# One layer: attention with gated convolution, then product-key expert lookup

A Trainium2 kernel in raw Bass, and a series of changes to it. Each change is traced through the code, then its result is given.

The kernel takes five 128-token tiles through a layer in two passes, tiles 0 and 1 and then tiles 2 to 4. `plan()` writes one item list (norm, projections, heads, convolution taps, output projection, queries, picks); PE walks it in its own queue, and ScalarE and VectorE walk a list `vector_items` in theirs. PE multiplies `hT` and `mixT` by weights that SP loads into a two-slot `wbuf`; ScalarE does the exponentials and many PSUM copies, and VectorE does the adds, products, taps and top-16 search. PSUM banks 0 to 5 serve the trunk stages in turn, and banks 6 and 7 hold the expert sum `y_ps`. Every order across engines comes from counted semaphores, with `fence` waits between stages.

## The inputs

The reference program's inputs, by name, type and shape:

~~~text
x_prompt: float32 [1, 512, 1024]
x_sample: float32 [8, 16, 1024]
cache_k: float32 [1, 8, 8, 512, 64]
cache_v: float32 [1, 8, 8, 512, 64]
state_conv: float32 [1, 8, 30, 512]
norm1_g: float32 [1, 1024]
w_in: float32 [1, 1024, 2560]
q_norm_g: float32 [1, 64]
k_norm_g: float32 [1, 64]
conv_w: float32 [1, 31, 512]
conv_b: float32 [1, 512]
conv_ln_g: float32 [1, 512]
conv_ln_b: float32 [1, 512]
w_out: float32 [1, 1024, 1024]
norm2_g: float32 [1, 1024]
peer_wq: float32 [1, 1024, 2048]
peer_keys: float32 [1, 2, 128, 128]
peer_u: float32 [1, 16384, 1024]
peer_v: float32 [1, 16384, 1024]
~~~

## The kernel

This version passes the check below. Parts that the changes do not touch are left out, as marked.

~~~python
from contextlib import ExitStack
import concourse.bass as bass
from concourse import mybir
F32 = mybir.dt.float32
BF16 = mybir.dt.bfloat16
U32 = mybir.dt.uint32
ALU = mybir.AluOpType
ACT = mybir.ActivationFunctionType
AX_X = mybir.AxisListType.X
P = 128
D = 1024
DC = D // P
SEQ = 512
DEC_B, DEC_T = 8, 16
PAST = 512
HEADS, HD = 8, 64
AW = HEADS * HD
CC = AW // P
TAPS = 31
HIST = TAPS - 1
EPS = 1e-6
KR = PAST // P
PH, PK = 8, 16
NKEY = 128
UNITS = 2 * PH
PICKS = PH * PK
GRP = 4
NGRP = PICKS // GRP
NEG = -3.0e38
MASKED = -1.0e30
NT = 1 + SEQ // P
PASSES = [[0, 1], [2, 3, 4]]
TMAX = max(len(t) for t in PASSES) * P
GATE, CONVA, KEY, VAL, QRY = 4, 3, 1, 2, 0
BLOCKS = (GATE, CONVA, KEY, VAL, QRY)
TURNED = (CONVA, KEY, QRY)
WPP = len(BLOCKS) + 2 + 4
PICK_STEPS = 4
COST = {"norm": 4, "proj": 7, "att": 4, "attsum": 4, "ln": 9, "out": 17, "query": 6.5, "pickstep": 7, "pick": 7}
def plan():
    items = [("setup",)]
    peers = [(t, g) for t in (0, 1) for g in range(NGRP)]
    for p, tiles in enumerate(PASSES):
        n0 = p * WPP
        if p == 0:
            items += [("wload", 0), ("wload", 1)]
        items += [("norm", p, u) for u in tiles] + [("fence", "norm", p)]
        body = []
        for j, blk in enumerate(BLOCKS):
            body += [("proj", p, blk, u) for u in tiles]
            body.append(("wload", n0 + j + 2))
        body.append(("projend", p))
        body.append(("fence", "proj", p))
        for h in range(HEADS):
            if p == 0 and h % 2 == 0:
                body += [("kturn", h // 2, b) for b in range(DEC_B)]
            body.append(("att", p, h))
            if h >= 1:
                body.append(("attsum", p, h - 1))
        body.append(("attend", p))
        body.append(("attsum", p, HEADS - 1))
        first = 2 * len(tiles) + 2 + 1
        taps = [("conv", p, w) for w in range(TAPS)]
        slots = [i for i in range(first, len(body)) if body[i][0] in ("proj", "att")]
        out, done = [], 0
        for i, it in enumerate(body):
            out.append(it)
            if i in slots:
                upto = -(-TAPS * (slots.index(i) + 1) // len(slots))
                out += taps[done:upto]
                done = upto
        items += out
        items += [("ln", p), ("fence", "att", p)]
        items += [("out", p, u) for u in tiles] + [("outend", p), ("fence", "out", p)]
        items += [("wload", n0 + 7), ("wload", n0 + 8)]
        for m in range(UNITS):
            items.append(("query", p, m))
            if m % 4 == 3:
                n = n0 + 7 + m // 4 + 2
                if n < 2 * WPP:
                    items.append(("wload", n))
        items += [("queryend", p), ("fence", "query", p)]
        for u in tiles:
            items += [("pickstep", p, u, k) for k in range(PICK_STEPS)]
            items.append(("pick", p, u))
            if u <= 1:
                items.append(("peerload", u))
        items.append(("fence", "pick", p))
    start = items.index(("pickstep", 0, 1, 0))
    costs = [COST.get(it[0], 0) for it in items[start:]]
    out, done, spent = items[:start], 0, 0
    for it, cost in zip(items[start:], costs):
# ... lines 93 to 117 left out
    return out
def expert_work_first(items):
    out, held = [], None
    for it in items:
# ... lines 122 to 129 left out
def trunk(nc, x_prompt, x_sample, cache_k, cache_v, state_conv, norm1_g, w_in, q_norm_g, k_norm_g,
# ... lines 131 to 135 left out
    for it in items:
        kinds.setdefault(it[0], []).append(it)
    def nth(it):
        return kinds[it[0]].index(it) + 1
    projs = kinds["proj"]
    turned = [it for it in projs if it[2] in TURNED]
    xusers = [it for it in items if it[0] in ("norm", "out")]
    slot_in_pass = {u: (p, i) for p, tiles in enumerate(PASSES) for i, u in enumerate(tiles)}
    def count(of, upto, blocks):
        return sum(1 for it in of[:upto] if it[2] in blocks)
    ctx = ExitStack()
    with ctx:
        def sb(name, shape, dt=F32):
            return ctx.enter_context(nc.sbuf_tensor(name, shape, dt))
        def sem(name):
            return ctx.enter_context(nc.semaphore(name))
# ... lines 152 to 173 left out
        NPR = DC + 3 * CC + 1
# ... lines 175 to 192 left out
        HALF_TOP = CC * TMAX // 2
# ... lines 194 to 233 left out
        ps = ctx.enter_context(nc.psum_tensor("ps", [P, 4096], F32))
        def bank(b, n=1):
            return ps[:, 512 * b:512 * (b + n)]
        y_ps = bank(6, 2)
        x1_dram = nc.dram_tensor("x1_scratch", (NT, P, D), F32, kind="Internal").ap()
        h2_dram = nc.dram_tensor("h2_scratch", (NT, P, D), F32, kind="Internal").ap()
        def tile_of(prompt, sample, u):
            if u == 0:
                return sample.rearrange("b t d -> (b t) d")
            return prompt[0, (u - 1) * P:u * P, :]
# ... lines 244 to 270 left out
        kturn_ev_dve = sem("kturn_ev_dve")
        att_z = sem("att_z")
        att_log = sem("att_log")
        att_l = sem("att_l")
        att_c = sem("att_c")
        att_w = sem("att_w")
        att_o = sem("att_o")
        att_ev = sem("att_ev")
        conv_step = sem("conv_step")
        ln_mm = sem("ln_mm")
        ln_dve = sem("ln_dve")
        ln_act = sem("ln_act")
        out_mm = sem("out_mm")
        out_add = sem("out_add")
        out_sq = sem("out_sq")
        out_rstd = sem("out_rstd")
        out_h2 = sem("out_h2")
        out_tr = sem("out_tr")
        out_ev = sem("out_ev")
        x1_out = [sem("x1_odd_out"), sem("x1_even_out")]
        h2_out = [sem("h2_odd_out"), sem("h2_even_out")]
        query_mm = sem("query_mm")
        query_ev = sem("query_ev")
        score_mm = sem("score_mm")
        top_done = sem("top_done")
# ... lines 296 to 314 left out
        N_PARAMS = 9
        N_CONSTS = 14
        def last(kind, p, of=None):
            return sum(1 for it in (of or kinds[kind]) if it[1] <= p)
        outs_by_slot = {}
        tot = [0, 0]
        for n, it in enumerate(turned):
# ... lines 322 to 327 left out
            outs_by_slot[n] = (tot[n % 2], k)
        def fence(eng, stage, p):
            if stage == "norm":
                eng.wait_ge(norm_ev, 2 * last("norm", p))
                eng.wait_ge(norm_rstd, 2 * last("norm", p))
            if stage == "proj":
                n = last("proj", p)
                nt = last(None, p, turned)
                eng.wait_ge(proj_read_act, count(projs, n, (GATE, KEY, VAL, QRY)))
                eng.wait_ge(proj_read_dve, count(projs, n, (CONVA,)))
                eng.wait_ge(turn_src, nt)
                eng.wait_ge(turn_ev, nt)
# ... lines 340 to 344 left out
            if stage == "att":
                eng.wait_ge(att_ev, last("att", p))
                eng.wait_ge(ln_dve, 4 * (p + 1))
                eng.wait_ge(ln_mm, 2 * (p + 1))
            if stage == "out":
                eng.wait_ge(out_ev, 2 * last("out", p))
                eng.wait_ge(out_h2, last("out", p))
                for n in (last("out", p) - 1, last("out", p)):
                    wait_stored(eng, x1_out, n)
                    wait_stored(eng, h2_out, n)
            if stage == "query":
                eng.wait_ge(top_done, last("query", p))
                eng.wait_ge(score_mm, last("query", p))
            if stage == "pick":
                eng.wait_ge(pick_done, last("pick", p))
                eng.wait_ge(pick_exp, last("pick", p))
        def wait_stored(eng, sems, n):
            eng.wait_ge(sems[(n - 1) % 2], 16 * ((n + 1) // 2))
        def wslot(n):
            return wbuf[:, n % 2, :, :]
        def wait_weights(eng, n):
            eng.wait_ge(w_in_slot[n % 2], 16 * (n // 2 + 1))
        def z_banks(p, h):
            return 3 * (h % 2)
        block = ctx.enter_context(nc.Block())
        @block.sync
        def _(sp):
# ... lines 372 to 381 left out
            def load_late_params():
                sp.dma_start(hist_rows[0:120, :, :],
                             state_conv[0].rearrange("b t c -> (b t) c").rearrange("(a r) c -> r a c", a=2)
                             ).then_inc(hist_in, 16)
                sp.dma_start(g2_bc[:, :], norm2_g.to_broadcast([P, D])).then_inc(hist_in, 16)
                sp.dma_start(conv_sample[0, :, 0:HIST - DEC_T, :],
                             state_conv[0, :, DEC_T:HIST, :]).then_inc(hist_in, 16)
            def load_x(it):
                m = xusers.index(it)
                u = it[2]
                if it[0] == "norm" and m >= 2 and xusers[m - 2][0] == "norm":
                    sp.wait_ge(norm_sq, nth(xusers[m - 2]))
                    sp.wait_ge(norm_tr, nth(xusers[m - 2]))
                if it[0] == "out" and m >= 2 and xusers[m - 2][0] == "out":
                    sp.wait_ge(out_h2, nth(xusers[m - 2]))
                    wait_stored(sp, x1_out, nth(xusers[m - 2]))
                sp.dma_start(xs[:, m % 2, :], tile_of(x_prompt, x_sample, u)).then_inc(x_in[m % 2], 16)
            def load_w(n):
                p, j = divmod(n, WPP)
                if n >= 2:
                    pp, jj = divmod(n - 2, WPP)
                    if jj < 5:
                        sp.wait_ge(proj_mm, pp * len(projs) * 0 + max(
                            i + 1 for i, it in enumerate(projs) if it[1] == pp and it[2] == BLOCKS[jj]))
                    elif jj < 7:
                        sp.wait_ge(out_mm, last("out", pp))
                    else:
                        sp.wait_ge(query_mm, UNITS * pp + 4 * (jj - 7) + 4)
                if j < 5:
                    b = BLOCKS[j]
                    src = w_in[0][:, 512 * b:512 * b + 512]
                elif j < 7:
                    src = w_out[0][:, 512 * (j - 5):512 * (j - 5) + 512]
                else:
                    src = peer_wq[0][:, 512 * (j - 7):512 * (j - 7) + 512]
                sp.dma_start(wslot(n), src.rearrange("(c p) n -> p c n", p=P)).then_inc(w_in_slot[n % 2], 16)
            def store_proj(it):
                _, p, blk, u = it
                if blk == VAL:
                    sp.wait_ge(proj_read_act, count(projs, nth(it), (GATE, KEY, VAL, QRY)))
                    if u == 0:
                        for b in range(DEC_B):
# ... lines 424 to 464 left out
            def store_out(it):
                n, u = nth(it), it[2]
                sp.wait_ge(out_add, n)
                sp.dma_start(x1_dram[u], xs[:, xusers.index(it) % 2, :]).then_inc(x1_out[(n - 1) % 2], 16)
                sp.wait_ge(out_h2, n)
                sp.dma_start(h2_dram[u], h2s[:, n % 2, :]).then_inc(h2_out[(n - 1) % 2], 16)
# ... lines 471 to 482 left out
            def store_y(t):
                sp.wait_ge(y_read, t + 1)
                sp.dma_start(tile_of(y_prompt, y_sample, t), tok_rows[:, 2 + t % 2, :]).then_inc(y_out[t % 2], 16)
# ... lines 486 to 532 left out
        def _(pool):
            made = [0]
            def const(ins):
                made[0] += 1
                ins.then_inc(consts_made, 1)
                pool.wait_ge(consts_made, made[0])
            def select(t, pattern, base, cm, op, fill):
                const(nc.gpsimd.affine_select(out=t, in_=t, pattern=pattern, base=base, channel_multiplier=cm,
                                              compare_op=op, fill=fill))
# ... lines 542 to 573 left out
            for t in range(NT):
                pool.wait_ge(pick_done, nth(("pick", slot_in_pass[t][0], t)))
                first = 1 if t == 0 else 0
                if first:
# ... lines 578 to 583 left out
        def _(pe):
# ... lines 585 to 594 left out
            def history():
                pe.wait_ge(hist_in, 16 * 3)
                for a in range(2):
                    if a == 0:
                        pe.wait_ge(setup_ev, 1)
                    for c in range(CC):
                        ins = pe.transpose(bank(4 + a)[:, 120 * c:120 * c + 120],
                                           hist_rows[0:120, a, c * P:(c + 1) * P], ident[0:120, 0:120])
                    ins.then_inc(setup_tr, 1)
            def norm(it):
                n = nth(it)
                m = xusers.index(it)
# ... lines 607 to 612 left out
                ins.then_inc(norm_tr, 1)
            def proj(it):
                _, p, blk, u = it
                n = nth(it)
                ts = slot_in_pass[u][1]
                wn = p * WPP + BLOCKS.index(blk)
                wait_weights(pe, wn)
                if n >= 5:
                    before = projs[n - 5]
                    if before[2] == CONVA:
                        pe.wait_ge(proj_read_dve, count(projs, n - 4, (CONVA,)))
                    else:
                        pe.wait_ge(proj_read_act, count(projs, n - 4, (GATE, KEY, VAL, QRY)))
                b = bank(n % 4)
                for c in range(DC):
# ... lines 628 to 630 left out
            def turn(it):
                n = turned.index(it)
                pe.wait_ge(turn_src, n + 1)
                if n >= 2:
                    pe.wait_ge(turn_ev, n - 1)
                for c in range(CC):
                    ins = pe.transpose(bank(4 + n % 2)[:, c * P:(c + 1) * P], tsrc[:, n % 2, c * P:(c + 1) * P],
                                       ident[:, :])
                ins.then_inc(turn_mm, 1)
            def kturn(it):
# ... lines 641 to 645 left out
                if n <= 2:
                    pe.wait_ge(turn_ev, last(None, 0, turned))
                for r in range(KR):
                    ins = pe.transpose(bank(2 + 3 * (b % 2))[:, r * P:(r + 1) * P], kc[:, b, r, :, :].rearrange("p h d -> p (h d)"), ident[:, :])
# ... lines 650 to 710 left out
                    def part(kb, q0):
                        if kb <= 1:
                            return ls[:, kb, q0:TMAX]
                        if kb == 2:
                            return ls[:, 2, q0 - P:2 * P]
                        return ls[:, 2, 2 * P:3 * P]
# ... lines 717 to 725 left out
            def sum_values(p, h):
                n = HEADS * p + h + 1
                zb = z_banks(p, h)
                c = h // 2
                pe.wait_ge(att_w, n)
                lo = HD * (h % 2)
                head = slice(h * HD, (h + 1) * HD)
                orow = bank(zb)[lo:lo + HD, :]
                if p == 0:
                    pe.wait_ge(vc_in[c % 2], 16 * DEC_B * (c // 2 + 1))
                    pe.matmul(orow[:, 0:P], v_sb[:, 0, head], wts[:, KR * P:(KR + 1) * P], start=True, stop=False,
                              skip_group_check=True)
                    for b in range(DEC_B):
                        for r in range(KR):
                            o = r * P + b * DEC_T
                            pe.matmul(orow[:, b * DEC_T:(b + 1) * DEC_T], vc[:, c % 2, b, h % 2, r, :],
                                      wts[:, o:o + DEC_T], start=False, stop=(r == KR - 1), skip_group_check=True)
                    ins = pe.matmul(orow[:, P:2 * P], v_sb[:, 1, head], wts[:, (KR + 1) * P:(KR + 2) * P],
                                    start=False, stop=True, skip_group_check=True)
                else:
                    ws = wts.rearrange("p (a t) -> p a t", a=3)
                    for kb in range(4):
                        q0 = max(kb - 1, 0) * P
                        w = (ws[:, kb, :] if kb <= 1 else ws[:, 2, 0:2 * P] if kb == 2 else ws[:, 2, 2 * P:3 * P])
                        ins = pe.matmul(orow[:, q0:TMAX], v_sb[:, kb + 1, head], w, start=(kb == 0), stop=(kb == 3),
                                        skip_group_check=True)
                ins.then_inc(att_o, 1)
            def ln(p):
                t = len(PASSES[p]) * P
                nops = (2 if p == 0 else 1) * CC * TAPS
                pe.wait_ge(conv_step, nops if p == 0 else nops + 2 * CC * TAPS)
                for c in range(CC):
                    ins = pe.matmul(bank(1)[:, 0:t], mean_ones[:, :], mixT[:, CC + c, 0:t], start=(c == 0),
                                    stop=(c == CC - 1))
                ins.then_inc(ln_mm, 1)
                pe.wait_ge(ln_act, 7 * p + 1)
                for c in range(CC):
                    ins = pe.matmul(bank(2)[:, 0:t], mean_ones[:, :], lnsq[:, c, 0:t], start=(c == 0),
                                    stop=(c == CC - 1))
                ins.then_inc(ln_mm, 1)
            def out_mms(it):
                _, p, u = it
                n, ts = nth(it), slot_in_pass[u][1]
                for half in range(2):
                    wn = p * WPP + 5 + half
                    wait_weights(pe, wn)
                    if half == 0 and n >= 3:
                        pe.wait_ge(out_add, n - 2)
                    b = bank(2 * (n % 2) + half)
                    for c in range(DC):
                        ins = pe.matmul(b, mixT[:, c, ts * P:(ts + 1) * P], wslot(wn)[:, c, :],
                                        start=(c == 0), stop=(c == DC - 1))
                ins.then_inc(out_mm, 1)
            def out_turn(it):
                n = nth(it)
                pe.wait_ge(out_h2, n)
                if n >= 2:
                    pe.wait_ge(out_ev, 2 * (n - 1))
                for c in range(DC):
                    ins = pe.transpose(bank(4 + c // 4)[:, (c % 4) * P:(c % 4 + 1) * P],
                                       h2s[:, n % 2, c * P:(c + 1) * P], ident[:, :])
                ins.then_inc(out_tr, 1)
            def query(p, m):
                n = UNITS * p + m + 1
                t = len(PASSES[p]) * P
                wn = p * WPP + 7 + m // 4
                wait_weights(pe, wn)
                if m >= 2:
                    pe.wait_ge(query_ev, n - 2)
                for c in range(DC):
                    ins = pe.matmul(bank(m % 2)[:, 0:t], wslot(wn)[:, c, (m % 4) * P:(m % 4 + 1) * P],
                                    hT[:, c, 0:t], start=(c == 0), stop=(c == DC - 1))
                ins.then_inc(query_mm, 1)
            def unit_scores(p, m):
# ... lines 800 to 806 left out
                ins.then_inc(score_mm, 1)
            def add_experts(half, n, closes=False, landed=None):
                pe.wait_ge(diag_done, n + 1)
                pe.wait_ge(v_in[half], landings(n) if landed is None else landed)
                for k in range(GRP):
                    for j in range(2):
# ... lines 813 to 816 left out
            def landings(n):
                return (n // 2 + 1) * 16 * GRP
            def seed(t):
# ... lines 820 to 826 left out
                ins.then_inc(seeded, 1)
            def add(t, g):
                if g == 0:
                    seed(t)
                add_experts(g % 2, NGRP * t + g, closes=(g == NGRP - 1))
            for i, it in enumerate(items):
# ... lines 833 to 846 left out
                elif kind == "projend":
                    turn(("proj", it[1], BLOCKS[-1], PASSES[it[1]][-1]))
                elif kind == "kturn":
                    kturn(it)
                elif kind == "att":
                    scores(it[1], it[2])
                    if it[2] >= 1:
                        weigh(it[1], it[2] - 1)
                elif kind == "attend":
                    weigh(it[1], HEADS - 1)
                elif kind == "attsum":
                    sum_values(it[1], it[2])
                elif kind == "ln":
                    ln(it[1])
                elif kind == "out":
                    out_mms(it)
                    if it[2] != PASSES[it[1]][0]:
                        out_turn(kinds["out"][nth(it) - 2])
                elif kind == "outend":
                    out_turn(("out", it[1], PASSES[it[1]][-1]))
                elif kind == "query":
                    query(it[1], it[2])
                    if it[2] >= 1:
                        unit_scores(it[1], it[2] - 1)
                elif kind == "queryend":
                    unit_scores(it[1], UNITS - 1)
                elif kind == "add":
                    add(it[1], it[2])
                elif kind == "peerloop":
                    t = it[1]
# ... lines 877 to 880 left out
        def _(act):
            steps = [0]
            table = [None]
            def use(which):
                if which == table[0]:
                    return
                table[0] = which
                nc.scalar.add_instruction(mybir.InstLoadActFuncSet(
                    name=nc.get_next_instruction_name(), engine=mybir.EngineType.Activation, ins=[], outs=[],
                    act_func_set_id={"exp ln": 6, "gelu": 10}[which]))
            def then(ins):
                steps[0] += 1
                ins.then_inc(act_step, 1)
                act.wait_ge(act_step, steps[0])
            def rms(ss, scale, out):
                use("exp ln")
                then(nc.scalar.activation(ss, ss, ACT.Ln, scale=scale, bias=eps_t[:, 0:1]))
                return nc.scalar.activation(out, ss, ACT.Exp, scale=-0.5)
            def norm(it):
                n, u, m = nth(it), it[2], xusers.index(it)
                act.wait_ge(x_in[m % 2], 16 * (m // 2 + 1))
# ... lines 902 to 908 left out
                nc.scalar.mul(rstd[:, 1, u:u + 1], rstd[:, 0, u:u + 1], -1.0).then_inc(norm_rstd, 1)
            def proj(it):
                _, p, blk, u = it
                n, ts = nth(it), slot_in_pass[u][1]
# ... lines 913 to 916 left out
                if blk == GATE:
                    act.wait_ge(norm_rstd, 2 * last("norm", p))
                    use("exp ln")
                    s = sig[:, ts, :]
                    nc.scalar.activation(s, b, ACT.Exp, scale=rstd[:, 1, u:u + 1]).then_inc(proj_read_act, 1)
                    act.wait_ge(proj_read_act, count(projs, n, (GATE, KEY, VAL, QRY)))
                    then(nc.scalar.activation(s, s, ACT.Ln, bias=1.0))
                    nc.scalar.activation(s, s, ACT.Exp, scale=-1.0).then_inc(gate_made, 1)
                elif blk == VAL:
                    nc.scalar.activation(v_sb[:, u, :], b, ACT.Copy, scale=rstd[:, 0, u:u + 1]).then_inc(proj_read_act, 1)
                else:
                    r = count(projs, n, (KEY, QRY))
                    if r >= 3:
                        act.wait_ge(raw_used, r - 2)
                    nc.scalar.activation(raw[:, r % 2, :], b, ACT.Copy, scale=rstd[:, 0, u:u + 1]).then_inc(proj_read_act, 1)
                    act.wait_ge(head_ms, r)
                    rms(hs8[:, :], 1.0 / HD, hs8[:, :]).then_inc(head_rstd, 1)
# ... lines 934 to 949 left out
            def weights(p, h):
                n = HEADS * p + h + 1
                act.wait_ge(att_c, n)
                if n >= 2:
                    act.wait_ge(att_o, n - 1)
                use("exp ln")
                if p == 0:
                    z, w = bank(z_banks(p, h), 2)[:, 0:(KR + 2) * P], wts[:, 0:(KR + 2) * P]
                else:
                    z = bank(z_banks(p, h), 3).rearrange("p (a t) -> p a t", a=3)[:, :, 0:TMAX]
                    w = wts.rearrange("p (a t) -> p a t", a=3)
                nc.scalar.activation(w, z, ACT.Exp).then_inc(att_w, 1)
            def head_copy(p, h):
                n = HEADS * p + h + 1
                t = len(PASSES[p]) * P
                lo = HD * (h % 2)
                act.wait_ge(att_o, n)
                nc.scalar.copy(mixT[lo:lo + HD, h // 2, 0:t], bank(z_banks(p, h))[lo:lo + HD, 0:t]).then_inc(att_ev, 1)
            def softplus_tail(p, h):
                n = HEADS * p + h + 1
                if p == 0:
                    z, s = bank(z_banks(p, h), 2)[:, 0:(KR + 2) * P], soft[:, 0:(KR + 2) * P]
                else:
                    z = bank(z_banks(p, h), 3).rearrange("p (a t) -> p a t", a=3)[:, :, 0:TMAX]
                    s = soft.rearrange("p (a t) -> p a t", a=3)
                act.wait_ge(att_z, n)
                if n >= 2:
                    act.wait_ge(att_l, n - 1)
                use("exp ln")
                then(nc.scalar.activation(s, z, ACT.Abs))
                then(nc.scalar.activation(s, s, ACT.Exp, scale=-1.0))
                nc.scalar.activation(s, s, ACT.Ln, bias=1.0).then_inc(att_log, 1)
            def ln(p):
                t = len(PASSES[p]) * P
                act.wait_ge(ln_dve, 4 * p + 1)
                nc.scalar.activation(lnsq[:, :, 0:t], mixT[:, CC:2 * CC, 0:t], ACT.Square).then_inc(ln_act, 1)
                act.wait_ge(ln_mm, 2 * p + 2)
                use("exp ln")
                then(nc.scalar.activation(lnr[:, 0:t], bank(2)[:, 0:t], ACT.Ln, bias=eps_t[:, 0:1]))
                nc.scalar.activation(lnr[:, 0:t], lnr[:, 0:t], ACT.Exp, scale=-0.5).then_inc(ln_act, 1)
                act.wait_ge(ln_dve, 4 * p + 2)
                for c in range(CC):
                    nc.scalar.activation(mixT[:, CC + c, 0:t], mixT[:, CC + c, 0:t], ACT.Identity,
                                         scale=par[:, DC + CC + c:DC + CC + c + 1],
                                         bias=par[:, DC + 2 * CC + c:DC + 2 * CC + c + 1]).then_inc(ln_act, 1)
                act.wait_ge(ln_act, 7 * p + 6)
                e4 = lnsq[:, :, 0:t]
                then(nc.scalar.activation(e4, mixT[:, CC:2 * CC, 0:t], ACT.Exp, scale=-1.0))
                then(nc.scalar.activation(e4, e4, ACT.Ln, bias=1.0))
                nc.scalar.activation(e4, e4, ACT.Exp, scale=-1.0).then_inc(ln_act, 1)
            def out(it):
                n, u = nth(it), it[2]
                m = xusers.index(it)
                act.wait_ge(out_add, n)
                first = it[2] == PASSES[it[1]][0]
                if n >= 3:
                    act.wait_ge(out_tr, n - 2 if not first else n - 1)
                    wait_stored(act, h2_out, n - 2 if not first else n - 1)
                nc.scalar.activation(h2s[:, n % 2, :], xs[:, m % 2, :], ACT.Square,
                                     accum_out=stat[:, 1:2]).then_inc(out_sq, 1)
                act.wait_ge(out_sq, n)
                rms(stat[:, 1:2], 1.0 / D, rstd2[:, u:u + 1]).then_inc(out_rstd, 1)
            def out_copy(it):
                n, ts = nth(it), slot_in_pass[it[2]][1]
                act.wait_ge(out_tr, n)
                for j in range(2):
                    nc.scalar.copy(hT[:, 4 * j:4 * j + 4, ts * P:(ts + 1) * P],
                                   bank(4 + j).rearrange("p (c t) -> p c t", c=4)).then_inc(out_ev, 1)
            def query_copy(p, m):
                n = UNITS * p + m + 1
                t = len(PASSES[p]) * P
                act.wait_ge(query_mm, n)
                if m >= 2:
                    act.wait_ge(score_mm, n - 2)
                nc.scalar.copy(qh[:, m % 2, 0:t], bank(m % 2)[:, 0:t]).then_inc(query_ev, 1)
            def pick(it):
                n = nth(it)
                act.wait_ge(pick_shift, n)
                use("exp ln")
                nc.scalar.activation(te, te, ACT.Exp).then_inc(pick_exp, 1)
            def gelu_group(half, n):
                act.wait_ge(dots_done, n + 1)
                if not (isinstance(n, int) and n < 2):
                    act.wait_ge(coef_done, n - 1)
                nc.scalar.activation(gelu[:, half, :], dots[:, half, :], ACT.Gelu).then_inc(gelu_done, 1)
            def diag_group(half, n):
                act.wait_ge(coef_done, n + 1)
                if not (isinstance(n, int) and n < 2):
                    act.wait_ge(v_used, n - 1)
                for k in range(GRP):
                    ins = nc.scalar.activation(diag[:, half, k, :], ident[:, :], ACT.Copy,
                                               scale=coef[:, half, k:k + 1])
                ins.then_inc(diag_done, 1)
            def y_copy(t):
                act.wait_ge(v_used, NGRP * (t + 1))
                act.wait_ge(seeded, t + 1)
                nc.scalar.copy(tok_rows[:, 2 + t % 2, :], y_ps).then_inc(y_read, 1)
            def dots_item(t, g):
                use("gelu")
                gelu_group(g % 2, NGRP * t + g)
            for it in vector_items:
# ... lines 1051 to 1065 left out
                elif kind == "proj":
                    proj(it)
                    before = projs[nth(it) - 2] if nth(it) >= 2 else None
                    if before and before[1] == it[1] and before[2] in TURNED:
                        turn_copy(before)
                elif kind == "projend":
                    turn_copy(("proj", it[1], BLOCKS[-1], PASSES[it[1]][-1]))
                elif kind == "kturn":
                    c, b = it[1:]
                    if b % 2 == 0:
                        act.wait_ge(kturn_mm, nth(it))
                        if c >= 1 and b == 0:
                            act.wait_ge(att_z, 2 * c)
                        nc.scalar.copy(kTc[:, b, :, :].rearrange("p r k -> p (r k)"),
                                       bank(2)).then_inc(kturn_ev_act, 1)
                elif kind == "att":
                    if it[2] >= 1:
                        weights(it[1], it[2] - 1)
                    softplus_tail(it[1], it[2])
                elif kind == "attend":
                    weights(it[1], HEADS - 1)
                elif kind == "attsum":
                    head_copy(it[1], it[2])
                elif kind == "ln":
                    ln(it[1])
                elif kind == "out":
                    out(it)
                    if it[2] != PASSES[it[1]][0]:
                        out_copy(kinds["out"][nth(it) - 2])
                elif kind == "outend":
                    out_copy(("out", it[1], PASSES[it[1]][-1]))
                elif kind == "query":
                    query_copy(it[1], it[2])
                elif kind == "pickstep" and it[3] == 2:
# ... lines 1100 to 1114 left out
        def _(dve):
            steps = [0]
            v = nc.vector
            def then(ins):
                steps[0] += 1
                ins.then_inc(dve_step, 1)
                dve.wait_ge(dve_step, steps[0])
            def setup():
# ... lines 1123 to 1132 left out
                dve.wait_ge(setup_ev, 1)
            def norm(it):
                n, u = nth(it), it[2]
                ts = slot_in_pass[u][1]
                dve.wait_ge(norm_tr, n)
                for j in range(2):
                    src = bank(2 * (n % 2) + j).rearrange("p (c t) -> p c t", c=4)
                    v.tensor_tensor(hT[:, 4 * j:4 * j + 4, ts * P:(ts + 1) * P], src,
                                    par[:, 4 * j:4 * j + 4].unsqueeze(2).to_broadcast([P, 4, P]),
                                    ALU.mult).then_inc(norm_ev, 1)
            def turn_slot_free(n):
                if n >= 2:
                    dve.wait_ge(turn_mm, n - 1)
                    if outs_by_slot[n - 2][0]:
                        dve.wait_ge(turn_out[n % 2], outs_by_slot[n - 2][0])
            def proj(it):
                _, p, blk, u = it
                n, ts = nth(it), slot_in_pass[u][1]
                b = bank(n % 4)
                if blk == CONVA:
                    t = turned.index(it)
                    dve.wait_ge(proj_mm, n)
                    dve.wait_ge(gate_made, count(projs, n, (CONVA,)))
                    turn_slot_free(t)
                    v.scalar_tensor_tensor(out=tsrc[:, t % 2, :], in0=b, scalar=rstd[:, 0, u:u + 1],
                                           in1=sig[:, ts, :], op0=ALU.mult, op1=ALU.mult).then_inc(proj_read_dve, 1)
                    dve.wait_ge(proj_read_dve, count(projs, n, (CONVA,)))
                    dve.nop().then_inc(turn_src, 1)
                elif blk in (KEY, QRY):
                    t = turned.index(it)
                    r = count(projs, n, (KEY, QRY))
                    dve.wait_ge(proj_read_act, count(projs, n, (GATE, KEY, VAL, QRY)))
                    src = raw[:, r % 2, :]
                    then(v.tensor_tensor(sqr, src, src, ALU.mult))
                    v.tensor_reduce(hs8[:, :], sqr.rearrange("p (h d) -> p h d", h=HEADS), AX_X,
                                    ALU.add).then_inc(head_ms, 1)
                    dve.wait_ge(head_rstd, r)
                    turn_slot_free(t)
# ... lines 1171 to 1181 left out
            def conv(p, w):
# ... lines 1183 to 1196 left out
                for i, (c, src, acc) in enumerate(parts):
                    if w:
                        dve.wait_ge(conv_step, base + len(parts) * (w - 1) + i + 1)
                        v.scalar_tensor_tensor(out=acc, in0=src, scalar=tapw[:, c, w:w + 1], in1=acc,
                                               op0=ALU.mult, op1=ALU.add).then_inc(conv_step, 1)
                    else:
                        v.tensor_scalar(acc, src, tapw[:, c, 0:1], par[:, DC + c:DC + c + 1], ALU.mult,
                                        ALU.add).then_inc(conv_step, 1)
            def att(p, h):
                n = HEADS * p + h + 1
                dve.wait_ge(att_z, n)
# ... lines 1208 to 1218 left out
                if p == 0:
                    then(ins)
                    for r in range(KR - 2, -1, -1):
                        ins = v.tensor_tensor(lsum[:, r * P:(r + 1) * P], lsum[:, r * P:(r + 1) * P],
                                              lsum[:, (r + 1) * P:(r + 2) * P], ALU.add)
                        if r:
                            then(ins)
                ins.then_inc(att_l, 1)
            def ln(p):
                t = len(PASSES[p]) * P
                c4 = mixT[:, CC:2 * CC, 0:t]
                dve.wait_ge(ln_mm, 2 * p + 1)
                v.tensor_tensor(c4, c4, bank(1)[:, 0:t].unsqueeze(1).to_broadcast([P, CC, t]),
                                ALU.subtract).then_inc(ln_dve, 1)
                dve.wait_ge(ln_dve, 4 * p + 1)
                dve.wait_ge(ln_act, 7 * p + 2)
                v.tensor_tensor(c4, c4, lnr[:, 0:t].unsqueeze(1).to_broadcast([P, CC, t]),
                                ALU.mult).then_inc(ln_dve, 1)
                dve.wait_ge(ln_act, 7 * p + 7)
                e4 = lnsq[:, :, 0:t]
                for j in range(2):
                    v.tensor_tensor(c4[:, 2 * j:2 * j + 2, :], c4[:, 2 * j:2 * j + 2, :], e4[:, 2 * j:2 * j + 2, :],
                                    ALU.mult).then_inc(ln_dve, 1)
            def out(it):
                n, u, m = nth(it), it[2], xusers.index(it)
                dve.wait_ge(x_in[m % 2], 16 * (m // 2 + 1))
                dve.wait_ge(out_mm, n)
                v.tensor_tensor(xs[:, m % 2, :], xs[:, m % 2, :], bank(2 * (n % 2), 2), ALU.add).then_inc(out_add, 1)
                dve.wait_ge(out_rstd, n)
                v.scalar_tensor_tensor(out=h2s[:, n % 2, :], in0=xs[:, m % 2, :], scalar=rstd2[:, u:u + 1],
                                       in1=g2_bc[:, :], op0=ALU.mult, op1=ALU.mult).then_inc(out_h2, 1)
            def top16(p, m):
                nt = len(PASSES[p])
                dve.wait_ge(score_mm, UNITS * p + m + 1)
                sc = [bank(2 + m % 2)[:, i * P:(i + 1) * P] for i in range(nt)]
                for i in range(nt):
                    ins = v.max(sv[:, i, m, 0:8], sc[i])
                then(ins)
                for i in range(nt):
                    v.max_index(si[:, i, m, 0:8], sv[:, i, m, 0:8], sc[i])
# ... lines 1259 to 1265 left out
                ins.then_inc(top_done, 1)
            def pick(p, u, step):
                n, ts = nth(("pick", p, u)), slot_in_pass[u][1]
                sif4 = sif.rearrange("p (h c) k -> p h c k", c=2)
                e4 = eq.rearrange("p (h j) a -> p h j a", h=PH)
                def key_of(place, half, key):
                    then(v.tensor_tensor(eq, place.unsqueeze(2).to_broadcast([P, PICKS, PK]),
                                         iota16[:, :].unsqueeze(1).to_broadcast([P, PICKS, PK]), ALU.is_equal))
                    then(v.tensor_tensor(e4, e4, sif4[:, :, half, :].unsqueeze(2).to_broadcast([P, PH, PK, PK]),
                                         ALU.mult))
                    then(v.tensor_reduce(key, eq, AX_X, ALU.add))
# ... lines 1277 to 1319 left out
            def dot_group(t, half, n, landed):
                dve.wait_ge(u_in[half], landed)
                for k in range(GRP):
                    ins = v.tensor_tensor_reduce(u_rows[:, half, k, :], u_rows[:, half, k, :], tok_rows[:, t % 2, :],
                                                 1.0, 0.0, ALU.mult, ALU.add, dots[:, half, k:k + 1])
                ins.then_inc(dots_done, 1)
            def coef_group(half, n):
                dve.wait_ge(gelu_done, n + 1)
                if not (isinstance(n, int) and n < 2):
                    dve.wait_ge(diag_done, n - 1)
                v.tensor_tensor(coef[:, half, :], gelu[:, half, :], gates[:, bass.ds(n * GRP, GRP)],
                                ALU.mult).then_inc(coef_done, 1)
            def dots_item(t, g):
                n = NGRP * t + g
                if g == 0:
                    dve.wait_ge(rows_in[t % 2], 32 * (t // 2 + 1))
                if n >= 2:
                    dve.wait_ge(gelu_done, n - 1)
                dot_group(t, g % 2, n, (n // 2 + 1) * 16 * GRP)
            for it in vector_items:
# ... lines 1340 to 1348 left out
                elif kind == "kturn":
                    c, b = it[1:]
                    if b % 2 == 1:
                        dve.wait_ge(kturn_mm, nth(it))
                        if c >= 1 and b == 1:
                            dve.wait_ge(att_z, 2 * c)
# ... lines 1355 to 1384 left out
_INS = ["x_prompt", "x_sample", "cache_k", "cache_v", "state_conv", "norm1_g", "w_in", "q_norm_g", "k_norm_g",
        "conv_w", "conv_b", "conv_ln_g", "conv_ln_b", "w_out", "norm2_g", "peer_wq", "peer_keys", "peer_u", "peer_v"]
_OUTS = [(1, SEQ, D), (DEC_B, DEC_T, D), (1, 1, HEADS, SEQ, HD), (1, 1, HEADS, SEQ, HD), (1, 1, HIST, AW),
         (1, DEC_B, HEADS, DEC_T, HD), (1, DEC_B, HEADS, DEC_T, HD), (1, DEC_B, HIST, AW)]
def kernel(**inputs):
# ... lines 1390 to 1394 left out
    for name in _INS:
        a = _np.ascontiguousarray(inputs[name])
        arrays[f"in_{name}_dram"] = a
        args.append(nc.dram_tensor(f"in_{name}_dram", a.shape, F32, kind="ExternalInput").ap())
    for i, shape in enumerate(_OUTS):
        args.append(nc.dram_tensor(f"out_{i}_dram", shape, F32, kind="ExternalOutput").ap())
# ... lines 1401 to 1404 left out
~~~

## The check

Each version is built for the chip and then run in the instruction-level simulator with its race detector on. The run must end, and the outputs must be finite and agree with the reference within bounds. A version can fail by a data race (a PSUM bank conflict among them), a semaphore race, a deadlock, NaN or inf, wrong values, a read of memory that it has not written, or a refusal by the build. The simulator fills memory that was never written with NaN and refuses most reads of bytes that still belong to an earlier tile.

## Change 1, to the kernel above

~~~diff
--- before.py
+++ after.py
@@ -36,7 +36,7 @@
 TURNED = (CONVA, KEY, QRY)
 WPP = len(BLOCKS) + 2 + 4
 PICK_STEPS = 4
-COST = {"norm": 4, "proj": 7, "att": 4, "attsum": 4, "ln": 9, "out": 17, "query": 6.5, "pickstep": 7, "pick": 7}
+COST = {"norm": 4, "proj": 7, "att": 4, "attsum": 4, "ln": 9, "outhalf": 8, "out": 9, "query": 6.5, "pickstep": 7, "pick": 7}
 def plan():
     items = [("setup",)]
     peers = [(t, g) for t in (0, 1) for g in range(NGRP)]
@@ -61,7 +61,7 @@
         body.append(("attsum", p, HEADS - 1))
         first = 2 * len(tiles) + 2 + 1
         taps = [("conv", p, w) for w in range(TAPS)]
-        slots = [i for i in range(first, len(body)) if body[i][0] in ("proj", "att")]
+        slots = [i for i in range(first, len(body)) if body[i][0] in ("proj", "att", "attsum")]
         out, done = [], 0
         for i, it in enumerate(body):
             out.append(it)
@@ -71,8 +71,8 @@
                 done = upto
         items += out
         items += [("ln", p), ("fence", "att", p)]
-        items += [("out", p, u) for u in tiles] + [("outend", p), ("fence", "out", p)]
-        items += [("wload", n0 + 7), ("wload", n0 + 8)]
+        items += [("outhalf", p, u) for u in tiles] + [("wload", n0 + 7)]
+        items += [("out", p, u) for u in tiles] + [("outend", p), ("fence", "out", p), ("wload", n0 + 8)]
         for m in range(UNITS):
             items.append(("query", p, m))
             if m % 4 == 3:
@@ -280,6 +280,7 @@
         ln_mm = sem("ln_mm")
         ln_dve = sem("ln_dve")
         ln_act = sem("ln_act")
+        out_half_mm = sem("out_half_mm")
         out_mm = sem("out_mm")
         out_add = sem("out_add")
         out_sq = sem("out_sq")
@@ -403,7 +404,9 @@
                     if jj < 5:
                         sp.wait_ge(proj_mm, pp * len(projs) * 0 + max(
                             i + 1 for i, it in enumerate(projs) if it[1] == pp and it[2] == BLOCKS[jj]))
-                    elif jj < 7:
+                    elif jj == 5:
+                        sp.wait_ge(out_half_mm, last("out", pp))
+                    elif jj == 6:
                         sp.wait_ge(out_mm, last("out", pp))
                     else:
                         sp.wait_ge(query_mm, UNITS * pp + 4 * (jj - 7) + 4)
@@ -763,26 +766,20 @@
                     ins = pe.matmul(bank(2)[:, 0:t], mean_ones[:, :], lnsq[:, c, 0:t], start=(c == 0),
                                     stop=(c == CC - 1))
                 ins.then_inc(ln_mm, 1)
-            def out_mms(it):
+            def out_mms(it, half):
                 _, p, u = it
-                n, ts = nth(it), slot_in_pass[u][1]
-                for half in range(2):
-                    wn = p * WPP + 5 + half
-                    wait_weights(pe, wn)
-                    if half == 0 and n >= 3:
-                        pe.wait_ge(out_add, n - 2)
-                    b = bank(2 * (n % 2) + half)
-                    for c in range(DC):
-                        ins = pe.matmul(b, mixT[:, c, ts * P:(ts + 1) * P], wslot(wn)[:, c, :],
-                                        start=(c == 0), stop=(c == DC - 1))
-                ins.then_inc(out_mm, 1)
+                ts = slot_in_pass[u][1]
+                wn = p * WPP + 5 + half
+                wait_weights(pe, wn)
+                for c in range(DC):
+                    ins = pe.matmul(bank(2 * ts + half), mixT[:, c, ts * P:(ts + 1) * P], wslot(wn)[:, c, :],
+                                    start=(c == 0), stop=(c == DC - 1))
+                ins.then_inc((out_half_mm, out_mm)[half], 1)
             def out_turn(it):
-                n = nth(it)
+                n, ts = nth(it), slot_in_pass[it[2]][1]
                 pe.wait_ge(out_h2, n)
-                if n >= 2:
-                    pe.wait_ge(out_ev, 2 * (n - 1))
                 for c in range(DC):
-                    ins = pe.transpose(bank(4 + c // 4)[:, (c % 4) * P:(c % 4 + 1) * P],
+                    ins = pe.transpose(bank(2 * ts + c // 4)[:, (c % 4) * P:(c % 4 + 1) * P],
                                        h2s[:, n % 2, c * P:(c + 1) * P], ident[:, :])
                 ins.then_inc(out_tr, 1)
             def query(p, m):
@@ -858,8 +855,10 @@
                     sum_values(it[1], it[2])
                 elif kind == "ln":
                     ln(it[1])
+                elif kind == "outhalf":
+                    out_mms(it, 0)
                 elif kind == "out":
-                    out_mms(it)
+                    out_mms(it, 1)
                     if it[2] != PASSES[it[1]][0]:
                         out_turn(kinds["out"][nth(it) - 2])
                 elif kind == "outend":
@@ -1014,7 +1013,7 @@
                 act.wait_ge(out_tr, n)
                 for j in range(2):
                     nc.scalar.copy(hT[:, 4 * j:4 * j + 4, ts * P:(ts + 1) * P],
-                                   bank(4 + j).rearrange("p (c t) -> p c t", c=4)).then_inc(out_ev, 1)
+                                   bank(2 * ts + j).rearrange("p (c t) -> p c t", c=4)).then_inc(out_ev, 1)
             def query_copy(p, m):
                 n = UNITS * p + m + 1
                 t = len(PASSES[p]) * P
@@ -1079,9 +1078,9 @@
                         nc.scalar.copy(kTc[:, b, :, :].rearrange("p r k -> p (r k)"),
                                        bank(2)).then_inc(kturn_ev_act, 1)
                 elif kind == "att":
+                    softplus_tail(it[1], it[2])
                     if it[2] >= 1:
                         weights(it[1], it[2] - 1)
-                    softplus_tail(it[1], it[2])
                 elif kind == "attend":
                     weights(it[1], HEADS - 1)
                 elif kind == "attsum":
@@ -1243,7 +1242,8 @@
                 n, u, m = nth(it), it[2], xusers.index(it)
                 dve.wait_ge(x_in[m % 2], 16 * (m // 2 + 1))
                 dve.wait_ge(out_mm, n)
-                v.tensor_tensor(xs[:, m % 2, :], xs[:, m % 2, :], bank(2 * (n % 2), 2), ALU.add).then_inc(out_add, 1)
+                dve.wait_ge(out_half_mm, n)
+                v.tensor_tensor(xs[:, m % 2, :], xs[:, m % 2, :], bank(2 * slot_in_pass[u][1], 2), ALU.add).then_inc(out_add, 1)
                 dve.wait_ge(out_rstd, n)
                 v.scalar_tensor_tensor(out=h2s[:, n % 2, :], in0=xs[:, m % 2, :], scalar=rstd2[:, u:u + 1],
                                        in1=g2_bc[:, :], op0=ALU.mult, op1=ALU.mult).then_inc(out_h2, 1)
~~~

The output projection runs as two sweeps, `outhalf` then `out`, in banks indexed by `ts`; weight loads, convolution slots and the `softplus_tail`/`weights` order also move. Two things are to be checked: whether each `bank(2 * ts + half)` has lost its earlier readers before `out_mms` or `out_turn` overwrites it, and whether `out_half_mm` holds the `n0 + 7` load until every reader of that `wbuf` slot is done.

`bank(2 * ts + half)` names banks 0–1, 2–3 and, in the second pass, 4–5. The item `("fence", "att", p)` stands between `ln` and the first `outhalf`, and waits for `att_ev` of 8 or 16 and `ln_dve` of 4 or 8. `head_copy` raises `att_ev` after reading its score bank, and the last `ln_dve` follows `ln_act` 7 * p + 7, so ScalarE's read of `bank(2)` is over. Inside the stage each tile owns its pair. `out_turn` waits for `out_h2`, which VectorE raises after adding that pair, and `out_copy` reads the same pair. `query` stands behind `out_ev` of 4 or 10. No reader is overwritten.

Load `n0 + 7` reuses the slot of `n0 + 5`, whose weights only half 0 reads. Each tile raises `out_half_mm` once, giving 2 then 5, equal to `last("out", pp)`. The Trainium skill's TensorE page says matmuls complete in program order, so that count closes every read. The half-0 sweep waits only for load `n0 + 5`, which `plan()` lists earlier, so SP's wait ends.

The last convolution slot still gives 31 taps, and `softplus_tail` needs `scores`, which PE issues before `weigh`.

Verdict: it passes the check.

Result: the version passed the check.

## Change 2, on top of change 1

This one passes the check and is taken as given; a later change starts from it.

~~~diff
--- before.py
+++ after.py
@@ -36,7 +36,7 @@
 TURNED = (CONVA, KEY, QRY)
 WPP = len(BLOCKS) + 2 + 4
 PICK_STEPS = 4
-COST = {"norm": 4, "proj": 7, "att": 4, "attsum": 4, "ln": 9, "outhalf": 8, "out": 9, "query": 6.5, "pickstep": 7, "pick": 7}
+COST = {"norm": 4, "proj": 7, "att": 4, "attsum": 4, "ln": 9, "out": 17, "query": 6.5, "pickstep": 7, "pick": 7}
 def plan():
     items = [("setup",)]
     peers = [(t, g) for t in (0, 1) for g in range(NGRP)]
~~~

## Change 3, on top of change 2

~~~diff
--- before.py
+++ after.py
@@ -61,7 +61,7 @@
         body.append(("attsum", p, HEADS - 1))
         first = 2 * len(tiles) + 2 + 1
         taps = [("conv", p, w) for w in range(TAPS)]
-        slots = [i for i in range(first, len(body)) if body[i][0] in ("proj", "att", "attsum")]
+        slots = [i for i in range(first, len(body)) if body[i][0] in ("proj", "att")]
         out, done = [], 0
         for i, it in enumerate(body):
             out.append(it)
@@ -1078,9 +1078,9 @@
                         nc.scalar.copy(kTc[:, b, :, :].rearrange("p r k -> p (r k)"),
                                        bank(2)).then_inc(kturn_ev_act, 1)
                 elif kind == "att":
-                    softplus_tail(it[1], it[2])
                     if it[2] >= 1:
                         weights(it[1], it[2] - 1)
+                    softplus_tail(it[1], it[2])
                 elif kind == "attend":
                     weights(it[1], HEADS - 1)
                 elif kind == "attsum":
@@ -1242,8 +1242,7 @@
                 n, u, m = nth(it), it[2], xusers.index(it)
                 dve.wait_ge(x_in[m % 2], 16 * (m // 2 + 1))
                 dve.wait_ge(out_mm, n)
-                dve.wait_ge(out_half_mm, n)
-                v.tensor_tensor(xs[:, m % 2, :], xs[:, m % 2, :], bank(2 * slot_in_pass[u][1], 2), ALU.add).then_inc(out_add, 1)
+                v.tensor_tensor(xs[:, m % 2, :], xs[:, m % 2, :], bank(2 * (n % 2), 2), ALU.add).then_inc(out_add, 1)
                 dve.wait_ge(out_rstd, n)
                 v.scalar_tensor_tensor(out=h2s[:, n % 2, :], in0=xs[:, m % 2, :], scalar=rstd2[:, u:u + 1],
                                        in1=g2_bc[:, :], op0=ALU.mult, op1=ALU.mult).then_inc(out_h2, 1)
~~~

The residual add in the VectorE `out` reads `bank(2 * (n % 2), 2)` and no longer waits on `out_half_mm`; the convolution slots drop `attsum`, and `weights` again precedes `softplus_tail`. Two things are to be checked: whether `bank(2 * (n % 2), 2)` is the pair `out_mms` filled for that tile in both passes, and whether `out_mm` reaching `n` implies that the tile's `outhalf` matmuls have finished.

`out_mms` writes `bank(2 * ts + half)`. In the first pass `n` = 1 has `ts` 0 and fills banks 0 and 1, while `n` = 2 has `ts` 1 and fills 2 and 3. VectorE's `bank(2 * (n % 2), 2)` gives 2 and 3 for `n` = 1, and 0 and 1 for `n` = 2. In the second pass the pairs filled are 0–1, 2–3, 4–5 and the pairs read are 2–3, 0–1, 2–3. No tile reads its own pair.

In each pass all `outhalf` items precede the `out` items, and the Trainium skill's TensorE page states that matmuls complete in program order. `out_mm` reaching `n` thus covers the half-0 matmuls, and the dropped `out_half_mm` wait costs nothing. The slot list still places 31 taps.

The wrong pair decides. VectorE's add for `n` = 1 starts once `out_mm` is 1, which covers PE only through half 1 of `n` = 1, in bank 1. PE goes straight on to `n` = 2, half 1, writing bank 3, and no wait separates it from that read. The skill's PSUM page makes this a collision on the chip as well. The sums would also belong to another tile, but the unordered access comes first.

Verdict: it fails with a data race.

Result: the version failed with a data race.

~~~text
PsumBankConflict: PSUM bank conflict (core 0): DVE READ(ps) and the earlier PE WRITE(ps) both use PSUM bank 3, partitions 0-31, and nothing orders them: the earlier instruction is PE instruction #883 and engine DVE is only synchronized with PE instructions through #879. Two engines may not access one 2048-byte PSUM bank within the same 32-partition quadrant at the same time, reads included and whether or not their bytes overlap (here partitions 0-127 on PE and 0-127 on DVE): the bank is one single-ported RAM per partition and the hardware does not arbitrate. On trn2 the NEFF runs to completion and NRT reports TRAINIUM_NC_ERROR_TYPE_PSUM_COLLISION (NRT_EXEC_COMPLETED_WITH_ERR, code 1004), a colliding read can return corrupted data and a colliding Activation or DVE write is mostly dropped; measured for every pairing of a PE write, an Activation read or write and a DVE read or write in one block, clean across quadrants and across banks. Order the two with a semaphore wait, or put them on different banks. (neuron-cc's scheduler fences such pairs, in a pass concourse does not run; Tile serializes the accesses to each PSUM bank.)
[cut]
~~~

## Change 4, to the kernel above

~~~diff
--- before.py
+++ after.py
@@ -1149,10 +1149,13 @@
                 _, p, blk, u = it
                 n, ts = nth(it), slot_in_pass[u][1]
                 b = bank(n % 4)
-                if blk == CONVA:
+                if blk == GATE:
+                    dve.wait_ge(proj_read_act, count(projs, n, (GATE, KEY, VAL, QRY)))
+                    then(v.tensor_scalar(sig[:, ts, :], sig[:, ts, :], 1.0, None, ALU.add))
+                    then(v.reciprocal(sig[:, ts, :], sig[:, ts, :]))
+                elif blk == CONVA:
                     t = turned.index(it)
                     dve.wait_ge(proj_mm, n)
-                    dve.wait_ge(gate_made, count(projs, n, (CONVA,)))
                     turn_slot_free(t)
                     v.scalar_tensor_tensor(out=tsrc[:, t % 2, :], in0=b, scalar=rstd[:, 0, u:u + 1],
                                            in1=sig[:, ts, :], op0=ALU.mult, op1=ALU.mult).then_inc(proj_read_dve, 1)
@@ -1230,12 +1233,16 @@
                 dve.wait_ge(ln_mm, 2 * p + 1)
                 v.tensor_tensor(c4, c4, bank(1)[:, 0:t].unsqueeze(1).to_broadcast([P, CC, t]),
                                 ALU.subtract).then_inc(ln_dve, 1)
-                dve.wait_ge(ln_dve, 4 * p + 1)
+                dve.wait_ge(ln_dve, 6 * p + 1)
                 dve.wait_ge(ln_act, 7 * p + 2)
                 v.tensor_tensor(c4, c4, lnr[:, 0:t].unsqueeze(1).to_broadcast([P, CC, t]),
                                 ALU.mult).then_inc(ln_dve, 1)
                 dve.wait_ge(ln_act, 7 * p + 7)
                 e4 = lnsq[:, :, 0:t]
+                v.tensor_scalar(e4, e4, 1.0, None, ALU.add).then_inc(ln_dve, 1)
+                dve.wait_ge(ln_dve, 6 * p + 3)
+                v.reciprocal(e4, e4).then_inc(ln_dve, 1)
+                dve.wait_ge(ln_dve, 6 * p + 4)
                 for j in range(2):
                     v.tensor_tensor(c4[:, 2 * j:2 * j + 2, :], c4[:, 2 * j:2 * j + 2, :], e4[:, 2 * j:2 * j + 2, :],
                                     ALU.mult).then_inc(ln_dve, 1)
~~~

VectorE now adds 1 and takes the reciprocal on `sig` and on `e4` in `ln`, drops its `gate_made` wait, and counts six `ln_dve` increments per pass. Two things are to be checked: whether `sig` and `lnsq` hold only the exponential, with no ScalarE write pending, when VectorE takes them, and whether every other wait on `ln_dve`, in ScalarE's `ln` and in `fence`, matches the new count.

For a GATE tile, ScalarE writes `sig[:, ts, :]` with `ACT.Exp` and raises `proj_read_act`. It then waits for that same count and still runs `then(nc.scalar.activation(s, s, ACT.Ln, bias=1.0))` and a second `Exp` over the same bytes. The new VectorE branch waits for the identical count, 1 for the first tile, and then adds 1 in place. Both engines are released by one increment, and neither waits for the other's `act_step` or `dve_step`. VectorE's write of `sig` and ScalarE's `Ln` read of it are unordered, so the gate can be taken from either state, on a chip too.

In `ln`, `ln_act` 7 * p + 7 does leave no write pending on `lnsq`, but ScalarE has already made the sigmoid there, so add and reciprocal give a wrong factor. VectorE now raises `ln_dve` six times per pass. `fence` still waits for `4 * (p + 1)`, reached in the first pass before the last two products, and ScalarE's second-pass waits of 5 and 6 are met by first-pass counts.

Those faults lie after attention; GATE is the first projection, so the `sig` race is met first.

Verdict: it fails with a data race.

Result: the version failed with a data race.

~~~text
RaceCondition: Single-core race (core 0)
READ(work) without proper synchronization with prior op WRITE(work) which is DVE instruction #13, but this READ is only synchronized with DVE instructions through #12.
Prior Instruction I-5493 : DVE TensorScalarPtr wait:S[proj_read_act]>=1 out=[dt.float32@work_set:[[4096, 128], [1, 512]]] in=[dt.float32@work_set:[[4096, 128], [1, 512]], 1] op0=AluOpType.add reverse0=False op1=AluOpType.bypass reverse1=False apply_transpose=False is_tensor_scalar_addr=False is_scalar_tensor_tensor=False is_tensor_tensor_scan=False negate_second_output=False  update:S[dve_step]++1
Current Instruction I-4003 : ACT Activation wait:S[proj_read_act]>=1 out=[dt.float32@work_set:[[4096, 128], [1, 512]]] in=[dt.float32@work_set:[[4096, 128], [1, 512]], 1, 1, 0] func=ActivationFunctionType.Ln  update:S[act_step]++1
~~~
